# A change to a kernel

A Trainium2 kernel in Tile. Each change is traced through the code before it is run; then its result is given, and at the end why.

## The inputs

From the reference program:

~~~python
D_MODEL = 1024
BATCH = 1
SEQ = 256
DEPTH = 2
GRID_W = 64
CTX_LEN = 256
HEAD_DIM = 64
ATTN_WIDTH = D_MODEL // 2
N_Q_HEADS = ATTN_WIDTH // HEAD_DIM
N_KV_HEADS = 2
Q_GROUP = N_Q_HEADS // N_KV_HEADS
KV_WIDTH = N_KV_HEADS * HEAD_DIM
ATTN_SCALE = HEAD_DIM ** -0.5
Q_BLOCK = 128
ROPE_THETA = 10000.0
POOL_WINDOWS = (2, 4, 8, 16)
POOL_WIDTH = D_MODEL - ATTN_WIDTH
POOL_GROUP_DIM = POOL_WIDTH // len(POOL_WINDOWS)
IN_A_WIDTH = ATTN_WIDTH + 2 * KV_WIDTH + POOL_WIDTH
OUT_A_WIDTH = ATTN_WIDTH + POOL_WIDTH
CHUNK = 128
GMLP_WIDTH = D_MODEL
GMLP_GROUPS = 8
GMLP_GROUP_DIM = GMLP_WIDTH // GMLP_GROUPS
D_FF = 2816
N_MOD = 9
EPS = 1e-6
N_EVEN = (DEPTH + 1) // 2
N_ODD = DEPTH // 2
kernel_name = "hybrid_attn_pool_gmlp_dit_trunk"
_drawn_inputs = setup_inputs
def setup_inputs(seed: int = 0) -> dict:
    key = jax.random.key(seed)
    ks = jax.random.split(key, 20)
    f32 = jnp.float32
    def nrm(k, shape, fan_in):
        return jax.random.normal(k, shape, f32) * (fan_in ** -0.5)
    def gain(k, shape):
        return 1.0 + 0.05 * jax.random.normal(k, shape, f32)
    return {
        "x": jax.random.normal(ks[0], (BATCH, SEQ, D_MODEL), f32),
        "c": jax.random.normal(ks[1], (BATCH, D_MODEL), f32),
        "ctx": jax.random.normal(ks[2], (BATCH, CTX_LEN, D_MODEL), f32),
        "c_ctx": jax.random.normal(ks[3], (D_MODEL,), f32),
        "w_mod": 0.5 * nrm(ks[4], (DEPTH, D_MODEL, N_MOD * D_MODEL), D_MODEL),
        "b_mod": 0.01 * jax.random.normal(ks[5], (DEPTH, N_MOD * D_MODEL), f32),
        "norm_g": gain(ks[6], (DEPTH, 3, D_MODEL)),
        "ffn_w13": nrm(ks[7], (DEPTH, 2, D_MODEL, 2 * D_FF), D_MODEL),
        "ffn_w2": nrm(ks[8], (DEPTH, 2, D_FF, D_MODEL), D_FF),
        "w_in_a": nrm(ks[9], (N_EVEN, D_MODEL, IN_A_WIDTH), D_MODEL),
        "qk_norm_g": gain(ks[10], (N_EVEN, 2, HEAD_DIM)),
        "pool_w": nrm(ks[11], (N_EVEN, len(POOL_WINDOWS), POOL_GROUP_DIM, POOL_GROUP_DIM), POOL_GROUP_DIM),
        "pool_scale": gain(ks[12], (N_EVEN, POOL_WIDTH)),
        "w_out_a": nrm(ks[13], (N_EVEN, OUT_A_WIDTH, D_MODEL), OUT_A_WIDTH),
        "w_in_c": nrm(ks[14], (N_ODD, D_MODEL, 2 * GMLP_WIDTH), D_MODEL),
        "v_norm_g": gain(ks[15], (N_ODD, GMLP_WIDTH)),
        "w_sp": nrm(ks[16], (N_ODD, GMLP_GROUPS, CHUNK, CHUNK), CHUNK),
        "b_sp": gain(ks[17], (N_ODD, GMLP_GROUPS, CHUNK)),
        "w_out_c": nrm(ks[18], (N_ODD, GMLP_WIDTH, D_MODEL), GMLP_WIDTH),
    }
def setup_inputs(seed=0):
    import zlib
    import numpy as np
    out = dict(_drawn_inputs(seed))
    spreads = {}
    factors = {'ctx': 5.028,
     'b_mod': 3.738,
     'qk_norm_g': 8.0,
     'pool_scale': 5.628,
     'v_norm_g': 5.251,
     'b_sp': 5.528}
    for name, (base, spread) in spreads.items():
        noise = np.random.default_rng([zlib.crc32(name.encode()), seed]).standard_normal(out[name].shape)
        drawn = base * np.exp(spread * noise) if base else spread * noise
        out[name] = __import__('jax').numpy.asarray(drawn.astype(out[name].dtype))
    for name, factor in factors.items():
        out[name] = (out[name] * factor).astype(out[name].dtype)
    return out
~~~

## The kernel

This version passes the check below.

~~~python
from contextlib import ExitStack
import numpy as np
import concourse.bass as bass
import concourse.tile as tile
from concourse import mybir
from concourse._compat import with_exitstack
F32 = mybir.dt.float32
F32R = mybir.dt.float32r
BF16 = mybir.dt.bfloat16
AF = mybir.ActivationFunctionType
ALU = mybir.AluOpType
AX = mybir.AxisListType
P = 128
D = 1024
NK = D // P
T = 256
FF = 2816
NF = FF // P
NH = NF // 2
EPS = 1e-6
NMOD = 72
NR = 3
WINDOWS = (2, 4, 8, 16)
ATTN_SCALE = 0.125
C_BMOD, C_NG, C_VG, C_PS, C_QK, C_END = 0, 144, 192, 200, 204, 206
K_BLK, K_ROT, K_COS, K_SIN, K_HSEL, K_END = 0, 128, 256, 512, 768, 770
@with_exitstack
def trunk(ctx: ExitStack, tc: tile.TileContext, I, out):
    nc = tc.nc
    V, S, PE = nc.vector, nc.scalar, nc.tensor
    const = ctx.enter_context(tc.tile_pool(name="const", bufs=1))
    wpool = ctx.enter_context(tc.tile_pool(name="wpool", bufs=1))
    tmp = ctx.enter_context(tc.tile_pool(name="tmp", bufs=1))
    pp = ctx.enter_context(tc.tile_pool(name="pp", bufs=8, space=bass.MemoryType.PSUM))
    def bank():
        return pp.tile([P, 512], F32, name="ps")
    X = const.tile([P, NK, 2 * T], F32, name="X")
    cc = const.tile([P, 2, D], F32, name="cc")
    par = const.tile([P, C_END], F32, name="par")
    ident = const.tile([P, P], F32, name="ident")
    ones = const.tile([P, P], F32, name="ones")
    AH = const.tile([P, NK, 516], F32R, name="AH")
    AL = const.tile([P, NK, 516], F32R, name="AL")
    rb = const.tile([P, 2 * T], F32, name="rb")
    acc = const.tile([P, 2 * T], F32, name="acc")
    mod = const.tile([P, 3, NMOD], F32, name="mod")
    gs = const.tile([P, 3, 3, NK], F32, name="gs")
    gate = const.tile([P, 3, 3, NK], F32, name="gate")
    epsb = const.tile([P, 1], F32, name="epsb")
    V.memset(epsb, EPS)
    V.memset(ones, 1.0)
    MOD_ORDER = [[j * NK + k for k in range(NK) for j in (0, 1)] + list(range(16, NMOD)),
                 list(range(NMOD))]
    def load_mod(layer, i, eng):
        w = wpool.tile([P, D], F32, name="wm", bufs=4)
        eng.dma_start(out=w, in_=I["w_mod"][layer, i])
        return w
    def use_mod(layer, i, w, pin=lambda ins: ins):
        ch = MOD_ORDER[layer][i]
        n = 2 if layer == 0 and ch < 40 else 1
        for st in range(n):
            res = w if st == n - 1 else tmp.tile([P, D], BF16, name="junk", bufs=1)
            pin(V.tensor_tensor_reduce(out=res, in0=w, in1=cc[:, st, :], scale=1.0,
                                       scalar=0.0, op0=ALU.mult, op1=ALU.add,
                                       accum_out=mod[:, 2 * layer + st, ch:ch + 1]))
    def finish_mod(layer, j, n=1, ks=slice(0, NK)):
        st = slice(2, 3) if layer else slice(0, 2 if j < 5 else 1)
        ns, nk = st.stop - st.start, ks.stop - ks.start
        m = mod.rearrange("p s (j k) -> p s j k", k=NK)[:, st, j:j + n, ks]
        b = par[:, C_BMOD + layer * NMOD:C_BMOD + (layer + 1) * NMOD]
        b = b.rearrange("p (j k) -> p j k", k=NK)[:, j:j + n, ks].unsqueeze(1)
        V.tensor_tensor(out=m, in0=m, in1=b.broadcast_to([P, ns, n, nk]), op=ALU.add)
        sub, kind = (j + n - 1) // 3, (j + n - 1) % 3
        last = m[:, :, n - 1]
        if kind == 1:
            g0 = C_NG + (layer * 3 + sub) * NK
            g = par[:, g0 + ks.start:g0 + ks.stop].unsqueeze(1).broadcast_to([P, ns, nk])
            V.scalar_tensor_tensor(out=gs[:, st, sub, ks], in0=last, scalar=1.0, in1=g,
                                   op0=ALU.add, op1=ALU.mult)
        if kind == 2:
            V.tensor_scalar(gate[:, st, sub, ks], last, 1.0 if j == 5 else 0.5, None, ALU.mult)
    mod_jobs = [(0, i) for i in range(16, NMOD)] + [(1, i) for i in range(NMOD)]
    room = [0.0]
    def run_mods(share):
        room[0] += share
        while mod_jobs:
            layer, i = mod_jobs[0]
            cost = 2 if layer == 0 and i < 40 else 1
            if room[0] < cost:
                return
            room[0] -= cost
            mod_jobs.pop(0)
            use_mod(layer, i, load_mod(layer, i, nc.gpsimd), tc.keep_in_program_order)
            if i % 8 == 7:
                finish_mod(layer, i // 8)
    def need_mods(layer, j):
        while mod_jobs and mod_jobs[0] <= (layer, 8 * j + 7):
            run_mods(1)
    def load_w(src, n, pin=lambda ins: ins):
        raw = wpool.tile([P, 2048], F32, name="raw", bufs=2)
        hi = wpool.tile([P, 2048], F32R, name="whi", bufs=3)
        lo = wpool.tile([P, 2048], F32R, name="wlo", bufs=3)
        nc.sync.dma_start(out=raw[:, :n], in_=src)
        for c in (slice(0, n // 2), slice(n // 2, n)):
            split(hi[:, c], lo[:, c], raw[:, c], pin)
        return hi, lo
    def in_tiles(hi, lo, mhs, offs, w, late=False):
        ps = [bank() for _ in mhs for _ in offs]
        for ks in ((range(NK - 1), range(NK - 1, NK)) if late else (range(NK),)):
            for i, mh in enumerate(mhs):
                cs = slice(mh * P, mh * P + P)
                for j, o in enumerate(offs):
                    for k in ks:
                        mm3(ps[i * len(offs) + j][:, :w], hi[:, k, cs], lo[:, k, cs],
                            AH[:, k, o:o + w], AL[:, k, o:o + w], k == 0, k == NK - 1)
        return ps
    def mm3(ps, wh, wl, xh, xl, first, last):
        PE.matmul(ps, wl, xh, start=first, stop=False)
        PE.matmul(ps, wh, xh, start=False, stop=False)
        PE.matmul(ps, wh, xl, start=False, stop=last)
    def split(hi, lo, src, pin=lambda ins: ins):
        S.copy(hi, src)
        pin(V.tensor_tensor(out=lo, in0=src, in1=hi.bitcast(F32), op=ALU.subtract))
    def square_acc(k, n):
        sq = tmp.tile([P, 2 * T], F32, name="sq", bufs=2)
        if k == 0:
            S.activation(out=acc[:, :n], in_=X[:, k, :n], func=AF.Square)
        else:
            S.activation(out=sq[:, :n], in_=X[:, k, :n], func=AF.Square)
            V.tensor_tensor(out=acc[:, :n], in0=acc[:, :n], in1=sq[:, :n], op=ALU.add)
    owed = []
    def rstd():
        if owed:
            n = owed.pop()
            ps = bank()
            PE.matmul(ps[:, :n], ones, acc[:, :n], start=True, stop=True)
            S.activation(out=rb[:, :n], in_=ps[:, :n], func=AF.Sqrt, scale=1.0 / D, bias=epsb)
            V.reciprocal(rb[:, :n], rb[:, :n])
    def prep_shift(off, sh):
        s2 = sh.unsqueeze(2).broadcast_to([P, NK, 2])
        V.tensor_copy(AH[:, :, off + T:off + T + 2], s2)
        V.tensor_tensor(out=AL[:, :, off + T:off + T + 2], in0=s2,
                        in1=AH[:, :, off + T:off + T + 2].bitcast(F32), op=ALU.subtract)
    def prep_raw(k, off, xs, g):
        S.activation(out=AH[:, k, off:off + T], in_=xs, func=AF.Identity, scale=g)
        V.scalar_tensor_tensor(out=AL[:, k, off:off + T], in0=xs, scalar=g,
                               in1=AH[:, k, off:off + T].bitcast(F32),
                               op0=ALU.mult, op1=ALU.subtract)
    def prep_full(k, off, xs, r, g, sh):
        h = tmp.tile([P, T], F32, name="hn", bufs=2)
        V.tensor_tensor(out=h, in0=xs, in1=r, op=ALU.mult)
        S.activation(out=h, in_=h, func=AF.Identity, scale=g, bias=sh)
        split(AH[:, k, off:off + T], AL[:, k, off:off + T], h)
    def glu(ps, defer, n, hi, lo):
        sa = tmp.tile([P, 2 * T], F32, name="sa", bufs=2)
        h32 = tmp.tile([P, 2 * T], F32, name="h32", bufs=2)
        if defer:
            cb = tmp.tile([P, 2], F32, name="cb", bufs=4)
            zb = tmp.tile([P, T], F32, name="hn", bufs=2)
            V.tensor_copy(cb[:, 0:1], ps[0][:, T:T + 1])
            V.tensor_copy(cb[:, 1:2], ps[1][:, T:T + 1])
            V.tensor_tensor(out=sa[:, :T], in0=ps[0][:, :T], in1=rb[:, :T], op=ALU.mult)
            S.activation(out=sa[:, :T], in_=sa[:, :T], func=AF.Silu, bias=cb[:, 0:1])
            V.tensor_tensor(out=zb, in0=ps[1][:, :T], in1=rb[:, :T], op=ALU.mult)
            V.scalar_tensor_tensor(out=h32[:, :T], in0=zb, scalar=cb[:, 1:2],
                                   in1=sa[:, :T], op0=ALU.add, op1=ALU.mult)
        else:
            S.activation(out=sa[:, :n], in_=ps[0][:, :n], func=AF.Silu)
            V.tensor_tensor(out=h32[:, :n], in0=ps[1][:, :n], in1=sa[:, :n], op=ALU.mult)
        split(hi, lo, h32[:, :n])
    def ffn(fi, layer, sub, n, mods, after, started=()):
        defer = n == T
        with tc.tile_pool(name=f"ffn{fi}", bufs=1) as fp:
            HH = fp.tile([P, NH, 2 * T], F32R, name="HH")
            HL = fp.tile([P, NH, 2 * T], F32R, name="HL")
            for half in range(2):
                hc = half * T if n == T else 0
                for fl in range(NH):
                    f = half * NH + fl
                    if f < len(started):
                        ps = started[f]
                    else:
                        hi, lo = load_w(I["w13"][fi, f], 2048)
                        hi = hi.rearrange("p (k c) -> p k c", k=NK)
                        lo = lo.rearrange("p (k c) -> p k c", k=NK)
                        ps = in_tiles(hi, lo, (0, 1), (0,), T + 2 if defer else n, late=f == 0)
                    rstd()
                    glu(ps, defer, n, HH[:, fl, hc:hc + n], HL[:, fl, hc:hc + n])
                    if f >= len(started) and (n > T or 3 <= f):
                        run_mods(mods[0])
                need_mods(layer, 3 * sub + 2)
                for m in range(NK):
                    hi, lo = load_w(I["w2"][fi, half, m], NH * P)
                    ps = bank()
                    for k in range(NH):
                        cs = slice(k * P, k * P + P)
                        mm3(ps[:, :n], hi[:, cs], lo[:, cs], HH[:, k, hc:hc + n],
                            HL[:, k, hc:hc + n], k == 0, k == NH - 1)
                    if half == 1 and n == T and m == 0:
                        after(None)
                    V.scalar_tensor_tensor(out=X[:, m, :T], in0=ps[:, :T],
                                           scalar=gate[:, 2 * layer, sub, m:m + 1], in1=X[:, m, :T],
                                           op0=ALU.mult, op1=ALU.add)
                    if n == 2 * T:
                        V.scalar_tensor_tensor(out=X[:, m, T:], in0=ps[:, T:n],
                                               scalar=gate[:, 1, sub, m:m + 1], in1=X[:, m, T:],
                                               op0=ALU.mult, op1=ALU.add)
                        if half == 1 and m == 0:
                            after(None)
                    if half == 1:
                        after(m)
                    if n > T or half == 0 or m < 4:
                        run_mods(mods[1])
    def next_norm(layer, sub, n):
        def after(m):
            need_mods(layer, 3 * sub + 1)
            sh0 = 3 * sub * NK
            if m is None:
                prep_shift(0, mod[:, 2 * layer, sh0:sh0 + NK])
                if n == 2 * T:
                    prep_shift(T + 2, mod[:, 1, sh0:sh0 + NK])
                return
            prep_raw(m, 0, X[:, m, :T], gs[:, 2 * layer, sub, m:m + 1])
            if n == 2 * T:
                prep_raw(m, T + 2, X[:, m, T:], gs[:, 1, sub, m:m + 1])
            square_acc(m, n)
            if m == NK - 1:
                owed.append(n)
        return after
    def out_proj(src, srcs, layer, after, loaded=()):
        for mp in range(4):
            hi, lo = loaded[mp] if mp < len(loaded) else load_w(src[mp], 2048)
            hi = hi.rearrange("p (k c) -> p k c", k=NK)
            lo = lo.rearrange("p (k c) -> p k c", k=NK)
            for mh in range(2):
                m = 2 * mp + mh
                cs = slice(mh * P, mh * P + P)
                ps = bank()
                for k in range(NK):
                    mm3(ps[:, :T], hi[:, k, cs], lo[:, k, cs], srcs[k][0], srcs[k][1],
                        k == 0, k == NK - 1)
                if m == 0:
                    after(None)
                V.scalar_tensor_tensor(out=X[:, m, :T], in0=ps[:, :T],
                                       scalar=gate[:, 2 * layer, 1, m:m + 1], in1=X[:, m, :T],
                                       op0=ALU.mult, op1=ALU.add)
                after(m)
    def mixer_a(after):
        with tc.tile_pool(name="mixa", bufs=1) as mp:
            poolw = mp.tile([P, 4, P], F32, name="poolw")
            cst = mp.tile([P, K_END], F32, name="cst")
            nc.sync.dma_start(out=cst, in_=I["cst"])
            rot = cst[:, K_ROT:K_ROT + P]
            cosT = cst[:, K_COS:K_COS + T]
            sinT = cst[:, K_SIN:K_SIN + T]
            hsel = cst[:, K_HSEL:K_HSEL + 2]
            nc.sync.dma_start(out=poolw, in_=I["pool_w"])
            OH = AH[:, :, T + 2:2 * T + 2]
            OL = AL[:, :, T + 2:2 * T + 2]
            QH, QL = (wpool.tile([P, 4, T], F32R, name="wm", bufs=4) for _ in range(2))
            KH, KL = (wpool.tile([P, 2, T], F32R, name="wm", bufs=4) for _ in range(2))
            VV = mp.tile([P, 4, P], F32, name="VV")
            kz, vz, ksq = (X[:, 2 * i:2 * i + 2, T:] for i in range(3))
            qs = mp.tile([P, 4, 2, 2], F32, name="qs")
            wcur = {}
            def weights(pair):
                if pair not in wcur:
                    hi, lo = load_w(I["w_in_a"][pair], 2048)
                    wcur[pair] = (hi.rearrange("p (k c) -> p k c", k=NK),
                                  lo.rearrange("p (k c) -> p k c", k=NK))
                return wcur[pair]
            def proj(pair, mh, dst, ps=None, part=0):
                if ps is None:
                    ps = in_tiles(*weights(pair), (mh,), (0,), T + 2)[0]
                c = mp.tile([P, 1], F32, name="col", bufs=8)
                V.tensor_copy(c, ps[:, T:T + 1])
                V.tensor_tensor(out=dst, in0=ps[:, :T], in1=rb[:, part * T:part * T + T],
                                op=ALU.mult)
                return c
            def rotate(z, n):
                zs = tmp.tile([P, 2 * T], F32, name="h32", bufs=2)[:, :n * T]
                zs3 = zs.rearrange("p (a t) -> p a t", a=n)
                V.tensor_tensor(out=zs3, in0=z, in1=sinT.unsqueeze(1).broadcast_to([P, n, T]),
                                op=ALU.mult)
                V.tensor_tensor(out=z, in0=z, in1=cosT.unsqueeze(1).broadcast_to([P, n, T]),
                                op=ALU.mult)
                ps = bank()[:, :n * T]
                PE.matmul(ps, rot, zs, start=True, stop=True)
                V.tensor_tensor(out=z, in0=ps.rearrange("p (a t) -> p a t", a=n), in1=z, op=ALU.add)
            def kv(mh, part, ps):
                z = (kz, vz)[mh][:, part]
                c = proj(0, mh, z, ps, part)
                S.activation(out=z, in_=z, func=AF.Identity, bias=c)
                if mh == 0:
                    S.activation(out=ksq[:, part], in_=z, func=AF.Square)
            def k_norm():
                ps = bank()
                for i in range(4):
                    PE.matmul(ps[:, 2 * i:2 * i + 2], ksq[:, i // 2, i % 2 * P:i % 2 * P + P], hsel,
                              start=True, stop=True)
                rk = mp.tile([P, 8], F32, name="rk")
                S.activation(out=rk, in_=ps[:, 0:8], func=AF.Sqrt, scale=1.0 / 64, bias=epsb)
                V.reciprocal(rk, rk)
                return rk
            def k_scale(rk):
                ps = spread([rk[:, 2 * i:2 * i + 2] for i in range(4)])
                V.scalar_tensor_tensor(out=kz, in0=kz, scalar=par[:, C_QK + 1:C_QK + 2],
                                       in1=ps.rearrange("p (a t) -> p a t", a=2),
                                       op0=ALU.mult, op1=ALU.mult)
            def spread(cols):
                ps = bank()
                for i, c in enumerate(cols):
                    for g in range(2):
                        PE.matmul(ps[64 * g:64 * g + 64, i * P:i * P + P],
                                  c[:, g:g + 1].broadcast_to([P, 64]), ident, start=True, stop=True)
                return ps
            def k_rope():
                rotate(kz[:, 0:1], 1)
                split(KH, KL, kz)
            def v_turn():
                ps = bank()
                for i in range(4):
                    PE.transpose(ps[:, i * P:i * P + P],
                                 vz[:, i // 2, i % 2 * P:i % 2 * P + P], ident)
                S.copy(VV, ps.rearrange("p (i c) -> p i c", i=4))
            qz, qsq = {}, {}
            def q_proj(t):
                if t % 2 == 0:
                    qz[t // 2] = mp.tile([P, 2, T], F32, name="qz", bufs=2)
                z = qz[t // 2][:, t % 2]
                sq = mp.tile([P, T], F32, name="qsq", bufs=4)
                c = proj(1 + t // 2, t % 2, z)
                S.activation(out=sq, in_=z, func=AF.Square, bias=c)
                g = par[:, C_QK:C_QK + 1]
                cg = mp.tile([P, 1], F32, name="col", bufs=8)
                V.tensor_tensor(out=cg, in0=c, in1=g, op=ALU.mult)
                S.activation(out=z, in_=z, func=AF.Identity, scale=g, bias=cg)
                qsq[t] = sq
            def q_sums(t):
                sq = qsq.pop(t)
                for b in range(2):
                    c = 4 * t + 2 * b
                    PE.matmul(qps[:, c:c + 2], sq[:, b * P:b * P + P], hsel, start=True, stop=True)
            def q_rope(h):
                z = qz.pop(h)
                rotate(z, 2)
                split(QH[:, 2 * h:2 * h + 2], QL[:, 2 * h:2 * h + 2], z)
            def q_norm():
                q16 = qs.rearrange("p t b h -> p (t b h)")
                S.activation(out=q16, in_=qps[:, 0:16], func=AF.Sqrt, scale=1.0 / 64, bias=epsb)
                V.reciprocal(q16, q16)
                V.tensor_scalar(q16, q16, ATTN_SCALE, None, ALU.mult)
            pds = {}
            def p_proj(gi):
                w = WINDOWS[gi]
                icnt = mp.tile([P, T], F32, name="icnt", bufs=2)
                nc.sync.dma_start(out=icnt, in_=I["icnt"][gi].partition_broadcast(P))
                pb = mp.tile([P, T + 16], F32, name="pb", bufs=2)
                nc.gpsimd.memset(pb[:, 0:8], 0.0)
                nc.gpsimd.memset(pb[:, 8 + T:], 0.0)
                mid = pb[:, 8:8 + T]
                c = proj(0, 0, mid, pps.pop(gi))
                S.activation(out=mid, in_=mid, func=AF.Identity, bias=c)
                cur, width, step = pb, T + 16, 1
                while step < w:
                    nxt = mp.tile([P, T + 16], F32, name="pw", bufs=2)
                    V.tensor_tensor(out=nxt[:, :width - step], in0=cur[:, :width - step],
                                    in1=cur[:, step:width], op=ALU.add)
                    cur, width, step = nxt, width - step, 2 * step
                st = 8 - w // 2
                pd = mp.tile([P, T], F32, name="pd", bufs=2)
                V.tensor_tensor(out=pd, in0=cur[:, st:st + T], in1=icnt, op=ALU.mult)
                V.tensor_tensor(out=pd, in0=pd, in1=mid, op=ALU.subtract)
                pds[gi] = pd
            def p_finish(gi):
                ps = bank()
                PE.matmul(ps[:, :T], poolw[:, gi], pds.pop(gi), start=True, stop=True)
                g = par[:, C_PS + gi:C_PS + gi + 1]
                S.activation(out=OH[:, gi], in_=ps[:, :T], func=AF.Identity, scale=g)
                V.scalar_tensor_tensor(out=OL[:, gi], in0=ps[:, :T], scalar=g,
                                       in1=OH[:, gi].bitcast(F32), op0=ALU.mult, op1=ALU.subtract)
            pes, pts = {}, {}
            su = mp.tile([P, 4, 2, 2], F32, name="su")
            ri = mp.tile([P, 4, 2, 2], F32, name="ri")
            def score(v):
                t, b = v // 2, v % 2
                bs = slice(b * P, b * P + P)
                ps = [bank(), bank()]
                own = [slice(64 * g, 64 * g + 64) for g in range(2)]
                for i, (q, k) in enumerate(((QL, KH), (QH, KH), (QH, KL))):
                    for g in range(2):
                        PE.matmul(ps[g], q[own[g], t, bs], k[own[g]], start=i == 0, stop=i == 2)
                for g in range(2):
                    st = mp.tile([P, 1], F32, name="st", bufs=6)
                    sc = qs[:, t, b, g:g + 1]
                    V.reduce_max(out=st[:, 0:1], in_=ps[g], axis=AX.X)
                    V.tensor_scalar(st[:, 0:1], st[:, 0:1], sc, -1.0, ALU.mult, ALU.mult)
                    pe = tmp.tile([P, 2 * T], F32, name="sa", bufs=2) if v % 3 == 2 else \
                        mp.tile([P, 2 * T], F32, name="pe", bufs=4)
                    S.activation(out=pe, in_=ps[g], func=AF.Exp, scale=sc, bias=st[:, 0:1],
                                 accum_out=su[:, t, b, g:g + 1])
                    pes[v, g] = pe
                if b == 1:
                    V.reciprocal(ri[:, t], su[:, t])
            def turn(v):
                t, b = v // 2, v % 2
                bs = slice(b * P, b * P + P)
                for g in range(2):
                    if b == 0:
                        pts[t, g] = mp.tile([P, 4, T], F32, name="pt", bufs=4)
                    ps = bank()
                    pe = pes.pop((v, g))
                    for i in range(4):
                        PE.transpose(ps[:, i * P:i * P + P], pe[:, i * P:i * P + P], ident)
                    S.copy(pts[t, g][:, :, bs], ps.rearrange("p (i q) -> p i q", i=4))
            def attend(t):
                av = bank()
                pt = [pts.pop((t, g)) for g in range(2)]
                for i in range(4):
                    for g in range(2):
                        own = slice(64 * g, 64 * g + 64)
                        PE.matmul(av[own, :T], VV[:, i, own], pt[g][:, i], start=i == 0, stop=i == 3)
                ps = spread([ri[:, t, b] for b in range(2)])
                rs = tmp.tile([P, T], F32, name="hn", bufs=2)
                S.copy(rs, ps[:, :T])
                V.tensor_tensor(out=rs, in0=av[:, :T], in1=rs, op=ALU.mult)
                split(OH[:, 4 + t], OL[:, 4 + t], rs)
            psk = in_tiles(*weights(0), (0, 1), (0, T + 2), T + 2, late=True)
            rstd()
            for i in range(4):
                kv(i // 2, i % 2, psk[i])
            for t in range(4):
                q_proj(t)
            pps = {}
            def p_mm(gi):
                pps[gi] = in_tiles(*weights(3 + gi // 2), (gi % 2,), (0,), T + 2)[0]
            rk = k_norm()
            p_mm(0)
            qps = bank()
            for t in range(4):
                q_sums(t)
            k_scale(rk)
            q_rope(0)
            q_norm()
            p_mm(1)
            k_rope()
            v_turn()
            q_rope(1)
            score(0)
            p_mm(2)
            score(1)
            p_proj(0)
            p_proj(1)
            fill = {0: lambda: (p_mm(3), p_finish(0)), 1: lambda: (p_finish(1), p_proj(2)),
                    2: lambda: p_proj(3), 3: lambda: p_finish(2), 5: lambda: p_finish(3)}
            wout = []
            for v in range(8):
                if v + 2 < 8:
                    score(v + 2)
                if v in fill:
                    fill[v]()
                if v in (4, 6):
                    wout.append(load_w(I["w_out_a"][len(wout)], 2048, tc.keep_in_program_order))
                turn(v)
                if v % 2 == 0 and v:
                    attend(v // 2 - 1)
            attend(3)
            out_proj(I["w_out_a"], [(OH[:, k], OL[:, k]) for k in range(8)], 0, after, wout)
    def mixer_c(after):
        off = T + 2
        with tc.tile_pool(name="mixc", bufs=1) as mp:
            wsp = mp.tile([P, 8, P], F32, name="wsp")
            bsp = mp.tile([P, 8, P], F32, name="bsp")
            nc.sync.dma_start(out=wsp, in_=I["w_sp"])
            nc.sync.dma_start(out=bsp, in_=I["b_sp"].partition_broadcast(P))
            U = mp.tile([P, NK, T], F32, name="U")
            VT = mp.tile([P, 2, D], F32, name="VT")
            ss = mp.tile([P, 2, 2], F32, name="ss")
            rv = mp.tile([P, 2], F32, name="rv")
            OH = AH[:, :, off:off + T]
            OL = AL[:, :, off:off + T]
            wcur = {}
            def u_load(pair):
                if pair not in wcur:
                    hi, lo = load_w(I["w_in_cu"][pair], 2048)
                    wcur[pair] = (hi.rearrange("p (k c) -> p k c", k=NK),
                                  lo.rearrange("p (k c) -> p k c", k=NK))
            def u_tile(m, late=False):
                u_load(m // 2)
                ms = (0, 1) if late else (m % 2,)
                pss = in_tiles(*wcur[m // 2], ms, (0,), T + 2, late=late)
                rstd()
                for i, ps in enumerate(pss):
                    cb = tmp.tile([P, 2], F32, name="cb", bufs=4)
                    V.tensor_copy(cb[:, 0:1], ps[:, T:T + 1])
                    z = mp.tile([P, T], F32, name="z", bufs=2)
                    V.tensor_tensor(out=z, in0=ps[:, :T], in1=rb[:, :T], op=ALU.mult)
                    S.activation(out=U[:, m + i], in_=z, func=AF.Gelu_apprx_tanh, bias=cb[:, 0:1])
            def spatial(g):
                ps = bank()
                for b in range(2):
                    PE.matmul(ps[:, b * P:b * P + P], VT[:, b, g * P:g * P + P], wsp[:, g],
                              start=True, stop=True)
                t = mp.tile([P, T], F32, name="t", bufs=2)
                for b in range(2):
                    V.scalar_tensor_tensor(out=t[:, b * P:b * P + P], in0=ps[:, b * P:b * P + P],
                                           scalar=par[:, C_VG + g:C_VG + g + 1], in1=bsp[:, g],
                                           op0=ALU.mult, op1=ALU.add)
                V.tensor_tensor(out=t, in0=t, in1=U[:, g], op=ALU.mult)
                split(OH[:, g], OL[:, g], t)
            u_load(0)
            u_load(1)
            u_tile(0, late=True)
            for m in range(2, 6):
                for k in range(2 * (m - 2), 2 * (m - 1)):
                    prep_full(k, off, X[:, k, :T], rb[:, :T], gs[:, 2, 1, k:k + 1],
                              mod[:, 2, 3 * NK + k:3 * NK + k + 1])
                u_tile(m)
            for nh in range(2):
                ps = [bank(), bank()]
                for kh in range(2):
                    hi, lo = load_w(I["w_in_cv"][nh, kh], 2048)
                    for b in range(2):
                        for k4 in range(4):
                            k = kh * 4 + k4
                            ts = slice(off + b * P, off + b * P + P)
                            ws = slice(k4 * 512, k4 * 512 + 512)
                            PE.matmul(ps[b], AL[:, k, ts], hi[:, ws], start=(k == 0), stop=False)
                            PE.matmul(ps[b], AH[:, k, ts], hi[:, ws], start=False, stop=False)
                            PE.matmul(ps[b], AH[:, k, ts], lo[:, ws], start=False, stop=(k == 7))
                for b in range(2):
                    vs = VT[:, b, nh * 512:nh * 512 + 512]
                    S.activation(out=vs, in_=ps[b], func=AF.Gelu_apprx_tanh)
                    j = tmp.tile([P, 2 * T], F32, name="sq", bufs=2)
                    S.activation(out=j, in_=vs, func=AF.Square, accum_out=ss[:, b, nh:nh + 1])
            V.tensor_tensor(out=rv, in0=ss[:, :, 0], in1=ss[:, :, 1], op=ALU.add)
            S.activation(out=rv, in_=rv, func=AF.Sqrt, scale=1.0 / D, bias=epsb)
            V.reciprocal(rv, rv)
            for nh in range(2):
                for b in range(2):
                    vs = VT[:, b, nh * 512:nh * 512 + 512]
                    V.tensor_scalar(vs, vs, rv[:, b:b + 1], None, ALU.mult)
            u_tile(6)
            u_tile(7)
            for g in range(8):
                spatial(g)
            out_proj(I["w_out_c"], [(OH[:, k], OL[:, k]) for k in range(8)], 1, after)
    def start():
        ng = 4
        order = (0, 5, 6, 1, 7, 2, 3, 4)
        with tc.tile_pool(name="start", bufs=1) as sp:
            def get_raw(k):
                raw = sp.tile([P, ng, 2 * P], F32, name="raw4", bufs=2)
                nc.sync.dma_start(out=raw, in_=I["w13"][0, 0:ng, :, k * 2 * P:(k + 1) * 2 * P]
                                  .rearrange("f p c -> p f c"))
                return raw
            cs = sp.tile([P, 2 * NK + 2], F32, name="cs")
            nc.sync.dma_start(out=cs, in_=I["cs"])
            sel = cs[:, 2 * NK:]
            c32 = sp.tile([P, NK, 32], F32, name="c32")
            V.memset(c32, 0.0)
            nc.sync.dma_start(out=ident, in_=I["ident"])
            wm = {(0, 0): load_mod(0, 0, nc.sync)}
            for k in range(0, NK, 2):
                nc.sync.dma_start(out=X[:, k:k + 2], in_=I["xc"][:, k:k + 2])
            wm[0, 1] = load_mod(0, 1, nc.sync)
            S.activation(out=c32[:, :, 0:2], in_=cs[:, :2 * NK].rearrange("p (k s) -> p k s", k=NK),
                         func=AF.Silu)
            S.activation(out=rb[:, 0:1], in_=c32[:, 0, 0:1], func=AF.Sqrt, scale=0.0, bias=epsb)
            for st in range(2):
                for h in range(2):
                    ps = bank()
                    for k4 in range(4):
                        k = 4 * h + k4
                        PE.matmul(ps[:, k4 * P:k4 * P + P], c32[:, k, st:st + 1].broadcast_to([P, P]),
                                  ident, start=True, stop=True)
                    S.copy(cc[:, st, h * 512:h * 512 + 512], ps)
            nc.sync.dma_start(out=par, in_=I["par"])
            wn = [wpool.tile([P, 2, 2 * NR * P], F32, name=n, bufs=3 if i > 1 else 2)
                  for i, n in enumerate(("raw", "raw", "whi", "wlo"))]
            for i in range(4):
                nc.sync.dma_start(out=wn[i], in_=I["w_modr"][:, 2 * i:2 * i + 2])
            raws = {0: get_raw(0)}
            wm.update({(1, h): load_mod(0, 2 + h, nc.sync) for h in range(2)})
            raws[order[1]] = get_raw(order[1])
            ps = bank()
            for k in range(NK):
                sq = tmp.tile([P, 2 * T], F32, name="sq", bufs=2)
                S.activation(out=sq, in_=X[:, k], func=AF.Square)
                PE.matmul(ps, ones, sq, start=k == 0, stop=k == NK - 1)
            halves = [slice(st * T, st * T + T) for st in range(2)]
            for ts in halves:
                S.activation(out=rb[:, ts], in_=ps[:, ts], func=AF.Sqrt, scale=1.0 / D, bias=epsb)
            for h in range(2):
                use_mod(0, h, wm[0, h])
            finish_mod(0, 0, 2, slice(0, 1))
            sh = sp.tile([P, NK, ng - 2, 2 * P], F32R, name="sh")
            sl = sp.tile([P, NK, ng - 2, 2 * P], F32R, name="sl")
            wh, wl = ([wpool.tile([P, NK, 2 * P], F32R, name=n, bufs=3) for _ in range(2)]
                      for n in ("whi", "wlo"))
            def by_rows():
                row = sp.tile([P, 2 * NR * P], F32, name="row")
                ps = [bank() for _ in range(2)]
                for r in range(2):
                    for j in range(2):
                        for g in range(4):
                            k = 4 * r + g
                            PE.matmul(ps[j][32 * g:32 * g + 32, :NR * P], c32[:, k],
                                      wn[k // 2][:, k % 2, j * NR * P:(j + 1) * NR * P],
                                      start=r == 0, stop=r == 1)
                for j in range(2):
                    pin(S.copy(row[:, j * NR * P:(j + 1) * NR * P], ps[j][:, :NR * P]))
                ps = bank()
                for i in range(2 * NR):
                    PE.matmul(ps[:, 2 * i:2 * i + 2], row[:, i * P:i * P + P], sel,
                              start=True, stop=True)
                for st in range(2):
                    V.tensor_copy(mod[:, st, :16].rearrange("p (j k) -> p j k", j=2)[:, :, NK - NR:],
                                  ps[:, 0:4 * NR].rearrange("p (j k s) -> p s j k", j=2, k=NR)[:, st])
                finish_mod(0, 0, 2, slice(NK - NR, NK))
            pin = tc.keep_in_program_order
            xr0 = tmp.tile([P, 2 * T], F32, name="sa", bufs=2)
            for ts in halves:
                pin(V.reciprocal(rb[:, ts], rb[:, ts]))
                pin(V.tensor_tensor(out=xr0[:, ts], in0=X[:, order[0], ts], in1=rb[:, ts],
                                    op=ALU.mult))
            k = order[0]
            first = ((sh[:, k], sl[:, k], raws[k][:, :2]),) + tuple(
                (wh[i][:, k], wl[i][:, k], raws[k][:, 2 + i]) for i in range(2))
            for w, _, r in first:
                pin(S.copy(w, r))
            by_rows()
            pss = [[bank(), bank()] for _ in range(ng)]
            nxt = 1
            for i, k in enumerate(order):
                raw = raws.get(k) or get_raw(k)
                if i:
                    split(sh[:, k], sl[:, k], raw[:, :2])
                    split(wh[0][:, k], wl[0][:, k], raw[:, 2])
                    split(wh[1][:, k], wl[1][:, k], raw[:, 3])
                xr = tmp.tile([P, 2 * T], F32, name="sa", bufs=2) if i else xr0
                h = tmp.tile([P, 2 * T], F32, name="h32", bufs=2)
                def normed(ts, out):
                    st = ts.start // T
                    pin(S.activation(out=out, in_=xr[:, ts], func=AF.Identity,
                                     scale=gs[:, st, 0, k:k + 1], bias=mod[:, st, k:k + 1]))
                if i == 0:
                    for ts in halves:
                        normed(ts, AH[:, k, ts])
                        normed(ts, h[:, ts])
                    for ts in halves:
                        pin(V.tensor_tensor(out=AL[:, k, ts], in0=h[:, ts],
                                            in1=AH[:, k, ts].bitcast(F32), op=ALU.subtract))
                        if ts.start == 0:
                            for w, l, r in first:
                                pin(V.tensor_tensor(out=l, in0=r, in1=w.bitcast(F32),
                                                    op=ALU.subtract))
                else:
                    V.tensor_tensor(out=xr, in0=X[:, k], in1=rb, op=ALU.mult)
                    for ts in halves:
                        normed(ts, h[:, ts])
                if nxt < NK - NR and i in (0, 2, 4, 5):
                    for j in range(2):
                        use_mod(0, 2 * nxt + j, wm.get((nxt, j)) or
                                load_mod(0, 2 * nxt + j, nc.sync), tc.keep_in_program_order)
                    finish_mod(0, 0, 2, slice(nxt, nxt + 1))
                    nxt += 1
                if i:
                    split(AH[:, k, :2 * T], AL[:, k, :2 * T], h)
                def tile_of(f, ab, k):
                    c = slice(ab * P, ab * P + P)
                    return (sh[:, k, f, c], sl[:, k, f, c]) if f < 2 else \
                        (wh[f - 2][:, k, c], wl[f - 2][:, k, c])
                if i == 0:
                    for ts in halves:
                        for a, x in ((0, AH), (0, AL), (1, AH)):
                            for f in range(ng):
                                for ab in range(2):
                                    PE.matmul(pss[f][ab][:, ts], tile_of(f, ab, k)[a], x[:, k, ts],
                                              start=(a, ts.start) == (0, 0) and x is AH, stop=False)
                elif i < NK - 1:
                    for a, x in ((0, AH), (1, AH), (0, AL)):
                        for f in range(ng):
                            for ab in range(2):
                                PE.matmul(pss[f][ab], tile_of(f, ab, k)[a], x[:, k, :2 * T],
                                          start=False, stop=False)
                else:
                    for f in range(ng):
                        for ab in range(2):
                            mm3(pss[f][ab], *tile_of(f, ab, k), AH[:, k, :2 * T], AL[:, k, :2 * T],
                                False, True)
        return pss
    started = start()
    ffn(0, 0, 0, 2 * T, (4.6, 3), next_norm(0, 1, 2 * T), started)
    mixer_a(next_norm(0, 2, T))
    ffn(1, 0, 2, T, (0.5, 1), next_norm(1, 0, T))
    ffn(2, 1, 0, T, (0.5, 1), next_norm(1, 1, T))
    mixer_c(next_norm(1, 2, T))
    def store(m):
        if m is not None:
            nc.sync.dma_start(out=out[m * P:(m + 1) * P, :], in_=X[:, m, :T])
    ffn(3, 1, 2, T, (0.5, 1), store)
def _pack(x, c, ctx, c_ctx, w_mod, b_mod, norm_g, ffn_w13, ffn_w2, w_in_a, qk_norm_g, pool_w,
          pool_scale, w_out_a, w_in_c, v_norm_g, w_sp, b_sp, w_out_c):
    ac = np.ascontiguousarray
    r = {}
    xc = np.concatenate([x[0].T, ctx[0].T], axis=1)
    r["xc"] = ac(xc.reshape(NK, P, 2 * T).transpose(1, 0, 2))
    cT = np.stack([c[0], c_ctx]).reshape(2, NK, P).transpose(2, 1, 0).reshape(P, 2 * NK)
    sel = (np.arange(P)[:, None] % 32 == np.arange(2)[None]).astype(cT.dtype)
    r["cs"] = ac(np.concatenate([cT, sel], axis=1))
    r["w_modr"] = ac(w_mod[0][:, :2 * D].reshape(NK, P, 2, NK, P)[:, :, :, NK - NR:]
                     .transpose(1, 0, 2, 3, 4)).reshape(P, NK, 2 * NR * P)
    wm = w_mod.transpose(0, 2, 1).reshape(2, NMOD, P, D)
    order = [j * NK + k for k in range(NK) for j in (0, 1)] + list(range(16, NMOD))
    r["w_mod"] = ac(np.stack([wm[0][order], wm[1]]))
    w13 = ffn_w13.reshape(4, NK, P, 2, NF, P).transpose(0, 4, 2, 1, 3, 5)
    r["w13"] = ac(w13).reshape(4, NF, P, NK * 2 * P)
    w2 = ffn_w2.reshape(4, 2, NH, P, NK, P).transpose(0, 1, 4, 3, 2, 5)
    r["w2"] = ac(w2).reshape(4, 2, NK, P, NH * P)
    def pairs(w):
        n = w.shape[1] // (2 * P)
        return ac(w.reshape(NK, P, n, 2 * P).transpose(2, 1, 0, 3)).reshape(n, P, NK * 2 * P)
    heads = np.concatenate([np.concatenate([np.arange(64) + 64 * t, np.arange(64) + 64 * (t + 4)])
                            for t in range(4)])
    cols = np.concatenate([np.arange(512, 768), heads, np.arange(768, 1280)])
    r["w_in_a"] = pairs(w_in_a[0][:, cols])
    rows = np.concatenate([np.arange(512, 1024), heads])
    r["w_out_a"] = pairs(w_out_a[0][rows])
    r["w_in_cu"] = pairs(w_in_c[0][:, :D])
    wv = w_in_c[0][:, D:].reshape(2, 4, P, 2, 512).transpose(3, 0, 2, 1, 4)
    r["w_in_cv"] = ac(wv).reshape(2, 2, P, 2048)
    r["w_out_c"] = pairs(w_out_c[0])
    r["w_sp"] = ac(w_sp[0].transpose(2, 0, 1))
    r["b_sp"] = ac(b_sp[0])
    r["pool_w"] = ac(pool_w[0].transpose(1, 0, 2))
    r["par"] = ac(np.concatenate([
        b_mod.reshape(2 * NMOD, P).T, norm_g.reshape(6 * NK, P).T, v_norm_g[0].reshape(NK, P).T,
        pool_scale[0].reshape(4, P).T, np.concatenate([qk_norm_g[0], qk_norm_g[0]], axis=1).T],
        axis=1))
    f = np.float32
    blk = np.zeros((P, P), f)
    blk[:64, :64] = 1
    blk[64:, 64:] = 1
    rot = np.zeros((P, P), f)
    for m in range(P):
        if m % 32 < 16:
            rot[m + 16, m] = -1
        else:
            rot[m - 16, m] = 1
    inv = f(10000.0) ** (-np.arange(0, 32, 2, dtype=f) / f(32))
    t = np.arange(T)
    ang_r = (t // 64).astype(f)[:, None] * inv[None, :]
    ang_c = (t % 64).astype(f)[:, None] * inv[None, :]
    ang = np.concatenate([ang_r, ang_r, ang_c, ang_c], axis=1).astype(f)
    ang = np.concatenate([ang, ang], axis=1).T
    hsel = np.zeros((P, 2), f)
    hsel[:64, 0] = 1
    hsel[64:, 1] = 1
    r["cst"] = ac(np.concatenate([blk, rot, np.cos(ang), np.sin(ang), hsel], axis=1).astype(f))
    r["ident"] = np.eye(P, dtype=f)
    cnt = np.stack([np.clip(t + w // 2, 0, T) - np.clip(t - w // 2, 0, T) for w in WINDOWS])
    r["icnt"] = (1.0 / cnt).astype(f)
    return r
def kernel(**inputs):
    import concourse.bacc as _bacc
    from concourse.bass_utils import run_bass_kernel_spmd as _run
    arrays = _pack(**{k: np.asarray(v) for k, v in inputs.items()})
    nc = _bacc.Bacc("TRN2", target_bir_lowering=False, num_devices=1)
    arrays = {f"in_{k}": v for k, v in arrays.items()}
    aps = {k[3:]: nc.dram_tensor(k, v.shape, mybir.dt.from_np(v.dtype), kind="ExternalInput").ap()
           for k, v in arrays.items()}
    out = nc.dram_tensor("out_x", (D, T), F32, kind="ExternalOutput").ap()
    with tile.TileContext(nc) as tc:
        trunk(tc, aps, out)
    r = _run(nc, [arrays], core_ids=[0])
    return np.ascontiguousarray(r.results[0]["out_x"].T).reshape(1, T, D)
~~~

## The check

Each version is built for the chip and then run in the instruction-level simulator with its race detector on. The run must end, and the outputs must be finite and agree with the reference within bounds. A version can fail by a data race, a semaphore race, a deadlock, NaN or inf, wrong values, a read of memory that it has not written, or a refusal by the build. The simulator fills memory that was never written with NaN and refuses most reads of bytes that still belong to an earlier tile. Tile gives a tile its slot at its first write; tiles of one tag take their slots in the order in which the code first writes them, while other ready work may be reordered; a deadlock over slots is found when the kernel is built.

## Change 1, to the kernel above

~~~diff
--- before.py
+++ after.py
@@ -578,11 +578,11 @@
             nc.sync.dma_start(out=par, in_=I["par"])
             wn = [wpool.tile([P, 2, 2 * NR * P], F32, name=n, bufs=3 if i > 1 else 2)
                   for i, n in enumerate(("raw", "raw", "whi", "wlo"))]
+            raws = {0: get_raw(0)}
             for i in range(4):
                 nc.sync.dma_start(out=wn[i], in_=I["w_modr"][:, 2 * i:2 * i + 2])
-            raws = {0: get_raw(0)}
+            raws[order[1]] = get_raw(order[1])
             wm.update({(1, h): load_mod(0, 2 + h, nc.sync) for h in range(2)})
-            raws[order[1]] = get_raw(order[1])
             ps = bank()
             for k in range(NK):
                 sq = tmp.tile([P, 2 * T], F32, name="sq", bufs=2)
@@ -598,25 +598,24 @@
             sl = sp.tile([P, NK, ng - 2, 2 * P], F32R, name="sl")
             wh, wl = ([wpool.tile([P, NK, 2 * P], F32R, name=n, bufs=3) for _ in range(2)]
                       for n in ("whi", "wlo"))
-            def by_rows():
-                row = sp.tile([P, 2 * NR * P], F32, name="row")
-                ps = [bank() for _ in range(2)]
+            row = sp.tile([P, 2 * NR * P], F32, name="row")
+            psr = [bank() for _ in range(2)]
+            def rows():
                 for r in range(2):
                     for j in range(2):
                         for g in range(4):
                             k = 4 * r + g
-                            PE.matmul(ps[j][32 * g:32 * g + 32, :NR * P], c32[:, k],
+                            PE.matmul(psr[j][32 * g:32 * g + 32, :NR * P], c32[:, k],
                                       wn[k // 2][:, k % 2, j * NR * P:(j + 1) * NR * P],
                                       start=r == 0, stop=r == 1)
-                for j in range(2):
-                    pin(S.copy(row[:, j * NR * P:(j + 1) * NR * P], ps[j][:, :NR * P]))
-                ps = bank()
+            def turn_rows():
+                ps = psr[0][:, NR * P:]
                 for i in range(2 * NR):
                     PE.matmul(ps[:, 2 * i:2 * i + 2], row[:, i * P:i * P + P], sel,
                               start=True, stop=True)
                 for st in range(2):
-                    V.tensor_copy(mod[:, st, :16].rearrange("p (j k) -> p j k", j=2)[:, :, NK - NR:],
-                                  ps[:, 0:4 * NR].rearrange("p (j k s) -> p s j k", j=2, k=NR)[:, st])
+                    pin(V.tensor_copy(mod[:, st, :16].rearrange("p (j k) -> p j k", j=2)[:, :, NK - NR:],
+                                      ps[:, 0:4 * NR].rearrange("p (j k s) -> p s j k", j=2, k=NR)[:, st]))
                 finish_mod(0, 0, 2, slice(NK - NR, NK))
             pin = tc.keep_in_program_order
             xr0 = tmp.tile([P, 2 * T], F32, name="sa", bufs=2)
@@ -629,8 +628,8 @@
                 (wh[i][:, k], wl[i][:, k], raws[k][:, 2 + i]) for i in range(2))
             for w, _, r in first:
                 pin(S.copy(w, r))
-            by_rows()
-            pss = [[bank(), bank()] for _ in range(ng)]
+            rows()
+            pss = []
             nxt = 1
             for i, k in enumerate(order):
                 raw = raws.get(k) or get_raw(k)
@@ -648,6 +647,9 @@
                     for ts in halves:
                         normed(ts, AH[:, k, ts])
                         normed(ts, h[:, ts])
+                        if ts.start == 0:
+                            for j in range(2):
+                                pin(S.copy(row[:, j * NR * P:(j + 1) * NR * P], psr[j][:, :NR * P]))
                     for ts in halves:
                         pin(V.tensor_tensor(out=AL[:, k, ts], in0=h[:, ts],
                                             in1=AH[:, k, ts].bitcast(F32), op=ALU.subtract))
@@ -672,9 +674,14 @@
                     return (sh[:, k, f, c], sl[:, k, f, c]) if f < 2 else \
                         (wh[f - 2][:, k, c], wl[f - 2][:, k, c])
                 if i == 0:
-                    for ts in halves:
+                    for fs, ts in ((range(ng - 1), 0), (range(ng - 1), 1), ((ng - 1,), 0), ((ng - 1,), 1)):
+                        ts = halves[ts]
+                        if fs[0] == 0 and ts.start:
+                            turn_rows()
+                        if ts.start == 0:
+                            pss += [[bank(), bank()] for _ in fs]
                         for a, x in ((0, AH), (0, AL), (1, AH)):
-                            for f in range(ng):
+                            for f in fs:
                                 for ab in range(2):
                                     PE.matmul(pss[f][ab][:, ts], tile_of(f, ab, k)[a], x[:, k, ts],
                                               start=(a, ts.start) == (0, 0) and x is AH, stop=False)
~~~

### Trace

1. The hunks, in the diff's order.
- DMA order on `nc.sync`: `get_raw(0)` goes ahead of the four `wn` loads and `get_raw(order[1])` ahead of the two `load_mod` calls (tags `raw4`, `raw`, `whi`, `wlo`, `wm`).
- `by_rows` becomes `rows()` and `turn_rows()`. `row` and the two banks `psr` move to the outer scope, and the third bank becomes `psr[0][:, NR * P:]`. The `V.tensor_copy` into `mod` is pinned.
- `rows()` replaces `by_rows()`, and `pss` starts empty.
- In `i == 0`, the pinned `S.copy` of `psr` into `row` sits between the two halves of `normed`.
- The `i == 0` matmuls run for f 0..2 over both halves, then f 3 over both; `turn_rows()` comes before the second half of f 0..2, and `pss` grows by 3 pairs and then 1.

2. DMA order. Tag `raw4` has `bufs=2`. Its first two tiles are still k=0 and then k=5, so neither waits; the third, for `order[2]` = 6, comes at i=2 and waits for the readers of `raws[0]`. Those are the three `S.copy(w, r)` and three subtractions, all issued at i=0 or before. Tag `wm` still gets four tiles in the order (0,0), (0,1), (1,0), (1,1) with four slots. `wn` takes two `raw`, one `whi` and one `wlo`; `wh` and `wl` then take the other two of three. No queued DMA waits on anything issued behind it, so this hunk closes.

3. Names. `row`, `psr`, `wn` and `sel` are bound before `rows()` is called. `pin` is assigned after `turn_rows` is defined but before any call. The `k`, `i`, `ps` and `st` inside the functions are locals and do not disturb the outer `k` and `i`. `pss += ...` is in `start` itself, where `pss` is local. `range(ng - 1)[0]` is 0 and `(ng - 1,)[0]` is 3. The four trips are:
- fs 0..2, half 0: three pairs appended.
- fs 0..2, half 1: `fs[0] == 0 and ts.start` is true (256), so `turn_rows()` runs once.
- fs (3,), half 0: one pair appended, making `pss[3]` valid.
- fs (3,), half 1: no append and no turn.

4. PSUM slots: does the later release of `psr` leave too few banks? In order of first write the tiles are four for `cc`, one for the norm, two `psr`, six `pss` for f 0..2, then two for f 3. With 8 slots, `cc` and the norm may take 0..4, `psr` 5 and 6, and the first `pss` 7. The other five need 0..4, released by `S.copy(cc...)` and by the two Sqrt activations on the norm. Six plus two is exactly 8 live. `psr` tiles are created early, but a slot comes at the first write, which is in `rows()`, before any `pss`.

5. Does f 3 wait on something behind it? Its two banks need `psr[1]` free (last reader the second row copy) and `psr[0]` free (last reader the pinned `V.tensor_copy`). Both are written earlier in the code: `turn_rows()` on trip 2, f 3 on trip 3. The pinned Vector work ahead of that copy is AL, the three lows and `use_mod` for 2 and 3. It needs `normed`, the raw tiles, `cc` and `wm`, and none needs `pss[3]`. No cycle over slots.

6. Does pinning tie Scalar and PE in a circle? On Scalar the pinned order is three weight copies, AH half 0, h half 0, two row copies, AH half 1, h half 1. The row copies wait on `rows()` matmuls, which need only `wn` and `c32`. The f 0..2 half-0 matmuls need AH half 0, AL half 0 and the lows. AL half 0 needs h half 0, ahead of the row copies on Scalar. The turn matmuls need `row`; the half-1 matmuls need AH half 1. Every edge points back in the code's order, so even a strictly ordered run advances.

7. The shared bank. `psr[0]` holds row sums in columns 0..383; the turn writes 384..395, bytes 1536..1583 of 2048, inside one bank. Could `start=True` there spoil the sums? The Trainium skill (PSUM page) states that `first_mm` clears the written bits of the whole bank over the quadrants written, but not the data. The sums are closed by `stop=r == 1` and no later matmul adds to them. The first turn matmul also reads `row[:, 0:P]`, written by the j=0 copy, which is the copy that reads `psr[0]`; so that read has completed. For i = 3..5 the source is `row[:, 384:768]`, the j=1 copy. Six starts among themselves clear only bits, and each result keeps its data.

8. Is there a bank conflict around it? The j=1 copy reads bank `psr[1]` while turn matmuls may write `psr[0]`: different banks. The Vector copy reads `psr[0]` after all six matmuls, by dependency. Tile orders accesses of two engines within a bank, and the new tile in that slot waits on the release. Closed.

9. Accumulation in `pss`. For each f the first matmul in its bank is a=0, AH, half 0 with `start=True`; all others have False. On half 1 the a=0, AH matmul finds its bits clear, so it overwrites columns 256..511, and the AL and low products add. For f 3 the start happens on trip 3, in its own two banks, wiping the bits left by the rows and turn. Between halves no other start hits banks of f 0..2, because the turn is in `psr[0]`. Products per column half remain three, and later k all use `start=False`; `mm3(..., False, True)` ends the group.

10. `mod` for k 5..7. The copy fills chunks 5..7 and 13..15 for both `st` from a view of 12 columns ordered j, k, s; i = 3j+k-5 gives column 2i+s, which matches. `finish_mod(0, 0, 2, slice(5, 8))` follows, adding bias and writing `gs`. The first reader of k=5 is `normed` at i=1, after trip 2 of i=0. At i=0 `normed` reads k=0 only, finished by `slice(0, 1)`, and `use_mod` at i=0 writes chunks 1 and 9. No read precedes its writer.

11. Operands and space. Scalar and Vector read fp32 PSUM into SBUF; the Tensor engine reads fp32 `row` and `sel` and writes fp32 PSUM at a 4-byte boundary. `row` keeps its shape in `sp`, so SBUF is unchanged. The first writes under tags `sa` and `h32` keep their order.

12. Weighing. No fault was met. The riskiest new access is the turn inside `psr[0]`, whose banks are then handed to f 3; it closes on the `S.copy` into `row` that every turn matmul reads, and on `turn_rows()` standing before the third trip's append. The forecast is that the version passes.

Verdict before the run: it passes the check (chance of passing: 89 in 100).

### Result

The version passed the check.

## Why change 1 passed

A near version deadlocked:

~~~text
DeadlockException: Deadlock detected!
Tile ps_261 (needed by I-262, InstMatmult from kernel.py::614) is waiting for a slot of tag 'ps' (without tag= or offset=, a tile's tag is its name) of pool 'pp' (bufs=8); all of that tag's slots are held by ps_209, ps_210, ps_211, ps_212, ps_213, ps_214, ps_215, ps_216.
Tile sa_392 (needed by I-394, InstTensorTensor from kernel.py::661) is waiting for a slot of tag 'sa' (without tag= or offset=, a tile's tag is its name) of pool 'tmp' (bufs=2); all of that tag's slots are held by sa_302, sa_341.
[cut]
~~~

From that version to this one:

~~~diff
--- before.py
+++ after.py
@@ -610,5 +610,5 @@
                                       start=r == 0, stop=r == 1)
             def turn_rows():
-                ps = bank()
+                ps = psr[0][:, NR * P:]
                 for i in range(2 * NR):
                     PE.matmul(ps[:, 2 * i:2 * i + 2], row[:, i * P:i * P + P], sel,
@@ -630,5 +630,5 @@
                 pin(S.copy(w, r))
             rows()
-            pss = [[bank(), bank()] for _ in range(ng)]
+            pss = []
             nxt = 1
             for i, k in enumerate(order):
@@ -675,9 +675,12 @@
                         (wh[f - 2][:, k, c], wl[f - 2][:, k, c])
                 if i == 0:
-                    for ts in halves:
-                        if ts.start:
+                    for fs, ts in ((range(ng - 1), 0), (range(ng - 1), 1), ((ng - 1,), 0), ((ng - 1,), 1)):
+                        ts = halves[ts]
+                        if fs[0] == 0 and ts.start:
                             turn_rows()
+                        if ts.start == 0:
+                            pss += [[bank(), bank()] for _ in fs]
                         for a, x in ((0, AH), (0, AL), (1, AH)):
-                            for f in range(ng):
+                            for f in fs:
                                 for ab in range(2):
                                     PE.matmul(pss[f][ab][:, ts], tile_of(f, ab, k)[a], x[:, k, ts],
~~~

The tight place is the count of PSUM banks around `turn_rows()`. Tag `ps` has eight slots, and the eight `pss` tiles stay live through the accumulation over all eight `k`.

The near version created all eight before the loop, and its half-0 matmuls wrote every one before `turn_rows()` asked for a fresh `bank()`. The message fits that: `ps_261` waits while `ps_209` to `ps_216` hold all the slots, likely the eight `pss` banks. They are freed only after later `k`, and `k` = 5, next in `order`, needs the `mod` columns that the turn writes. The wait on `sa_392` is likely a consequence.

Here `ps = psr[0][:, NR * P:]` puts the turn in columns 384..395 of a bank already held, and only six `pss` banks are written before it: two plus six is eight. The last pair, for `f` 3, is appended after the turn, when both `psr` banks have had their last readers written. Reusing `psr[0]` while still writing all eight `pss` before the turn was not run.

Sharing the bank is sound: by the skill's PSUM page a `start=True` clears written bits, not data, and the row sums are already closed. The deciding rule, slots bounded by `bufs=8`, comes from the code and the message.

On a chip. No chip run of this version is shown, and a pass in the simulator leaves that open.

The trace in hindsight. The forecast was right. Steps 4 and 5 decided it: six `pss` plus two `psr` make eight live banks, and the pair for `f` 3 waits only on work written earlier. Step 7 closed the shared bank by the bits-not-data rule. No step's conclusion proved false here. Step 5's list of pinned Vector work left out the two reciprocals and the two `xr0` multiplies, which are pinned ahead of that copy too and need no `pss` bank. The pass settles the doubt over a slot cycle and, in the simulator, the turn's reuse of `psr[0]`. No step rested on left-out lines.

To carry over. When work that needs a PSUM bank is moved between the matmuls of long-lived accumulators, count the banks live at that point and, if they leave no slot for it, check that one is freed by work that does not depend on the moved part. If it shares a bank instead, check that the earlier group there is closed, since a start clears bits and not data.
